# A change to a kernel

A Trainium2 kernel in raw Bass. Each change is traced through the code before it is run; then its result is given, and at the end why.

## The inputs

From the reference program:

~~~python
D_MODEL = 1024
BATCH = 1
SEQ = 256
DEPTH = 1
NSA_HEADS = 8
NSA_KV_GROUPS = 2
NSA_HEAD_DIM = 64
NSA_WIDTH = NSA_HEADS * NSA_HEAD_DIM
NSA_KV_WIDTH = NSA_KV_GROUPS * NSA_HEAD_DIM
CMP_LEN = 32
CMP_STRIDE = 16
CMP_HIDDEN = 256
SEL_BLOCK = 64
SEL_TOPN = 16
WINDOW = 512
Q_BLOCK = 128
ROPE_THETA = 500000.0
ROPE_DIM = NSA_HEAD_DIM // 4
RET_HEADS = 4
RET_QK_DIM = 128
RET_V_DIM = 256
RET_QK_WIDTH = RET_HEADS * RET_QK_DIM
RET_V_WIDTH = RET_HEADS * RET_V_DIM
RET_CHUNK = 128
RET_ROPE_BASE = 10000.0
RMS_EPS = 1e-6
GN_EPS = 1e-6
PROJ_SIZES = (
    NSA_WIDTH,
    NSA_KV_WIDTH,
    NSA_KV_WIDTH,
    NSA_KV_WIDTH,
    NSA_KV_WIDTH,
    NSA_KV_WIDTH,
    NSA_KV_WIDTH,
    NSA_HEADS * 3,
    NSA_WIDTH,
    RET_QK_WIDTH,
    RET_QK_WIDTH,
    RET_V_WIDTH,
    RET_V_WIDTH,
    D_MODEL,
    D_MODEL,
)
PROJ_TOTAL = sum(PROJ_SIZES)
N_MEM = 256
SSD_EXPAND = 2
D_INNER = SSD_EXPAND * D_MODEL
SSD_HEAD_DIM = 64
SSD_HEADS = D_INNER // SSD_HEAD_DIM
def setup_inputs(seed=0):
    out = dict(first_inputs(seed))
    for name, value in second_inputs(seed + 1).items():
        if name != "x":
            out[name + "_2"] = value
    return out
def setup_inputs(seed=0):
    import zlib
    import numpy as np
    out = dict(_drawn_inputs(seed))
    spreads = {}
    factors = {'b_nsa_gate': 3.271,
     'cmp_pe_k': 8.0,
     'cmp_pe_v': 6.053,
     'norm_mix_2': 2.699,
     'conv_b_2': 3.283,
     'ssd_norm_2': 3.26,
     'q_a_norm_2': 8.0,
     'kv_a_norm_2': 6.017,
     'norm_xattn_2': 8.0,
     'norm_mem_2': 8.0,
     'b_router_group_2': 29.56,
     'b_router_expert_2': 34.92,
     'norm_final_2': 7.885,
     'd_skip_2': 3.025,
     'norm_moe_2': 8.0}
    for name, (base, spread) in spreads.items():
        noise = np.random.default_rng([zlib.crc32(name.encode()), seed]).standard_normal(out[name].shape)
        drawn = base * np.exp(spread * noise) if base else spread * noise
        out[name] = jnp.asarray(drawn.astype(out[name].dtype))
    for name, factor in factors.items():
        out[name] = (out[name] * factor).astype(out[name].dtype)
    return out
~~~

## The kernel

This version passes the check below. Parts that the changes do not touch are left out, as marked.

~~~python
import numpy as np
import concourse.bass as bass
from concourse import mybir
from contextlib import ExitStack
P, TT, S, DM = 128, 2, 256, 1024
UW = 2048
NRAW, NSPL = 3, 3
NSHARE = 21
EPS = 1e-6
TWO_PI = 6.283185307179586
PI_PARTS = (6.28125, 1.93500518798828125e-3, 3.019916050561733e-7)
NEXP = 32
TS = 32
# ... lines 14 to 34 left out
    def add(name, src, rows, cols, nk=4):
        for i, k0 in enumerate(range(0, rows // P, nk)):
# ... lines 37 to 99 left out
def bank_plan(units):
    G, W, O, ends = [], [], [], {}
    def gemm(name, jobs=None):
        jobs = jobs or [(name, 0), (name, 1)]
        G.extend(jobs)
        ends[jobs[-1]] = max(i for i, u in enumerate(units) if u[0] == name)
# ... lines 106 to 126 left out
    gemm("pa")
    gemm("pb")
    gemm("xbc0")
    for i in range(3):
        gemm(f"wq{i}")
    gemm("kn", [("kn", j) for j in range(4)])
    gemm("vv", [("vv", j) for j in range(4)])
    for n in ("xbc1", "xbc2", "xbc3", "xbc4", "xbc5", "gm0", "gm1"):
        gemm(n)
    G += [("om", j) for j in range(4)]
    for n in ("ym0", "ym1", "z0", "z1", "z2", "z3"):
        gemm(n)
    G += [("y", 0), ("y", 1)]
    gemm("gs0")
    G += [("y", 2), ("y", 3)]
    gemm("gs1")
# ... lines 143 to 149 stand in the diff
    for n in ("xv1", "xq0", "xq1", "xo0", "xo1"):
        gemm(n)
    G += [("m", j) for j in range(4)]
    gemm("rt", [("rt", 0)])
    W += [("kT", 0), ("Sc", 0), ("Tc", 0)]
    W += [("S", 0)]
    for u in range(16):
        W += [("S", u + 1)] * (u < 15) + [("T", u)]
    O += [("Oc", 0), ("Oc", 1)] + [("O", q) for q in range(4)]
    for h in range(4):
        W += [("QK", h), ("A", h)]
        O += [("R", h)]
    W += [("ya1", 0), ("ya1", 1)]
    ends[("ya1", 1)] = max(i for i, u in enumerate(units) if u[0] == "ya1")
    W += [("mem", j) for j in range(3)] + [("xk0", 0), ("xk0", 1)]
    ends[("xk0", 1)] = max(i for i, u in enumerate(units) if u[0] == "xk0")
    O += [("mem", 3)]
    W += [("qa", 0), ("qa", 1), ("ck", 0), ("kp", 0), ("mQ", 0), ("mS", 0)]
    for u in range(16):
        if u % 2 == 0 and u < 14:
            W += [("mQ", u // 2 + 1)]
        W += [("mS", u + 1)] * (u < 15) + [("mT", u)]
    O += [("mO", q) for q in range(4)]
    W += [("acum", 0), ("Bt", 0), ("CB", 0), ("CB", 1)]
    W += [("xt", i) for i in range(8)]
    for i in range(8):
# ... lines 176 to 181 stand in the diff
    counts = [0] * 8
    for pool, banks in ((G, (0, 1, 2, 3)), (W, (4, 5, 6)), (O, (7,))):
        for i, j in enumerate(pool):
            b = banks[i % len(banks)]
# ... lines 186 to 192 stand in the diff
    return jobs, total
def program(nc, x_d, mem_d, pos_d, cst_d, sml_d, dec_d, npost_d, nfin_d, w_d, ew_d, out_d):
    f32, f32r, bf16, i32 = mybir.dt.float32, mybir.dt.float32r, mybir.dt.bfloat16, mybir.dt.int32
    ACT, ALU, AX = mybir.ActivationFunctionType, mybir.AluOpType, mybir.AxisListType
    units = unit_plan()
    NU = len(units)
    WIDTH = [u[4] * len(u[5]) for u in units]
    UNIT = {}
    for i, u in enumerate(units):
        UNIT.setdefault(u[0], []).append(i)
    JOBS, TOTAL = bank_plan(units)
# ... lines 204 to 209 left out
    with ctx:
# ... lines 211 to 216 left out
        KB = 1024
# ... lines 218 to 221 left out
        xhi = at("xhi", o, [P, 16, S], f32r); o += 16 * KB
        xlo = at("xlo", o, [P, 16, S], f32r); o += 16 * KB
# ... lines 224 to 238 left out
        C = lambda n: sub(CONST, cst, n)
        D = lambda n: sub(SMALL, sml, n)
        ident, tri, stri, ones = C("ident"), C("tri"), C("stri"), C("ones")
        a = A
        xn = at("xn", a, [P, TT, DM])
# ... lines 244 to 246 left out
        mbT = at("mbT", a, [P, 8, S])
        a += 10432
        qk = at("qk", a, [P, TT, DM])
        mThi = at("mThi", a, [P, 8, S], f32r)
        a += 8 * KB
        vr = at("vr", a, [P, TT, DM])
        mTlo = at("mTlo", a, [P, 8, S], f32r)
        a += 8 * KB
        znT = at("znT", a, [P, 4, S])
# ... lines 256 to 260 left out
        maT = at("maT", a, [P, 8, S])
# ... lines 262 to 279 left out
        pT = at("pT", a, [P, 2, 512])
        cs = at("cs", a + 2 * KB, [P, 16, 15])
        a += 4 * KB
        tmp = at("tmp", a, [P, 2, 512])
# ... lines 284 to 294 left out
        ymT = at("ymT", a, [P, 8, S])
        a += 8 * KB
        xbc = at("xbc", a, [P, 24, S])
        gsT = at("gsT", a, [P, 8, S])
# ... lines 299 to 323 left out
        yt = at("yt", b0 + 26 * KB, [P, 2, 512])
        m2hi = at("m2hi", b0, [P, 8, S], f32r)
        m2lo = at("m2lo", b0 + 8 * KB, [P, 8, S], f32r)
# ... lines 327 to 370 left out
        xb = at("xb", base + 32 * KB, [P, 3, TT, DM], bf16)
        nfin = at("nfin", base + 32 * KB, [P, DM])
        negid = negb
# ... lines 374 to 389 left out
        ps = [ctx.enter_context(nc.psum_tensor(f"ps{i}", [P, 512], f32)) for i in range(8)]
        sems = {}
        def sem(name):
            if name not in sems:
                sems[name] = ctx.enter_context(nc.semaphore(name))
            return sems[name]
# ... lines 396 to 399 left out
        bank_done = [sem(f"bank_done{i}") for i in range(8)]
        def pj(job):
            return ps[JOBS[job][0]]
        def wait_full(eng, job):
            b, _, full, end, _ = JOBS[job]
            if end is not None:
                eng.wait_ge(weights_used, end + 1)
            else:
                eng.wait_ge(bank_full[b], full + 1)
        def wait_done(eng, job):
            b, k = JOBS[job][:2]
# ... lines 411 to 425 stand in the diff
        @block.sync
        def _(sp):
            further = {}
            for t in range(TT):
                sp.dma_start(x[:, t, :], x_d[:, t, :]).then_inc(sem(f"x{t}_loaded"), 16)
            sp.dma_start(cst[:, 0:P], cst_d[:, 0:P]).then_inc(sem("ident_loaded"), 16)
            sp.dma_start(raw[:, 0, :], w_d[0]).then_inc(raw_loaded[0], 16)
            sp.dma_start(sml[:, :], sml_d).then_inc(sem("sml_loaded"), 16)
            sp.dma_start(cst[:, P:], cst_d[:, P:]).then_inc(sem("cst_loaded"), 16)
            sp.dma_start(posi[:, :], pos_d).then_inc(sem("pos_loaded"), 16)
            for n in range(1, NRAW):
                sp.dma_start(raw[:, n, :], w_d[n]).then_inc(raw_loaded[n], 16)
            for n in range(NRAW, NSHARE + NRAW):
                sp.wait_ge(lo_ready, n + 1 - NRAW)
                sp.wait_ge(lo_shared, n + 1 - NRAW)
                sp.dma_start(raw[:, n % NRAW, :], w_d[n]).then_inc(raw_loaded[n % NRAW], 16)
            free = UNIT["wp1"][-1]
            with sp.Fori(NSHARE // NRAW + 1, free // NRAW) as i:
                for j in range(NRAW):
                    sp.wait_ge(lo_ready, i * NRAW + (j + 1 - NRAW))
                    sp.dma_start(raw[:, j, :], w_d[bass.ds(i * NRAW + j, 1), :, :].rearrange("u p n -> (u p) n")).then_inc(raw_loaded[j], 16)
            def expert_unit(n):
# ... lines 448 to 450 left out
                if n == 0:
                    sp.wait_ge(weights_used, free + 1)
                if 7 <= n < 10:
                    sp.wait_ge(lo_ready, NU - 9 + n)
                if n == 10:
                    sp.wait_ge(weights_used, NU - 1)
                if n == 15:
                    sp.wait_ge(weights_used, NU)
                if n == 19:
                    sp.wait_ge(sem("residual_in"), 1)
                    sp.wait_ge(sem("mn_ready"), 2)
                if n >= NRING:
                    held, which_part, _ = RING[n - NRING]
                    sp.wait_ge(sem(("first_used", "gu_full", "y_full")[which_part]), held + 1)
                dst = ring[n % NRING]
                if kind == "e":
                    sp.dma_start(dst, ew_d[3 * k + part]).then_inc(ring_loaded[n % NRING], 16)
                    return
                if part == 0:
                    sp.wait_ge(sem("over_ready"), 1)
                    which = sp.value_load(overi[0:1, 0, k:k + 1], min_val=0, max_val=NEXP - 1)
                    more = sp.value_load(overi[0:1, 1, k:k + 1], min_val=0, max_val=1)
                    further[k] = (which, more)
                which, more = further[k]
                sp.dma_start(dst, ew_d[bass.ds(which * 3 + part, 1), :, :].rearrange("u p n -> (u p) n"), cond=more > 0).then_inc(ring_loaded[n % NRING], 16)
            asked = 0
            for n in range(free // NRAW * NRAW, NU):
                sp.wait_ge(lo_ready, n + 1 - NRAW)
                sp.dma_start(raw[:, n % NRAW, :], w_d[n]).then_inc(raw_loaded[n % NRAW], 16)
# ... lines 480 to 484 left out
            sp.wait_ge(sem("out_ready"), 1)
            sp.dma_start(out_d[:, 0, 0:512], outp[:, 0, 0:512]).then_inc(sem("out_stored"), 16)
            sp.wait_ge(sem("last_ready"), 1)
            sp.dma_start(out_d[:, 1, 0:512], outp[:, 1, 0:512]).then_inc(sem("out_stored"), 16)
            sp.wait_ge(sem("out_ready"), 2)
            sp.dma_start(out_d[:, 0, 512:1024], outp[:, 0, 512:1024]).then_inc(sem("out_stored"), 16)
        @block.gpsimd
        def _(pool):
            def lo(n, width):
# ... lines 494 to 501 left out
            pool.wait_ge(sem("mn_ready"), 2)
            nc.gpsimd.iota(islot[:, :], [[0, 2], [1, 2 * TS]], base=0, channel_multiplier=0, allow_small_or_imprecise_dtypes=True).then_inc(sem("islot_ready"), 1)
        @block.scalar
        def _(act):
            made = [0]
            def hi_upto(last):
                while made[0] <= min(last, NU - 1):
# ... lines 509 to 513 left out
                    act.activation(whi[:, n % NSPL, 0:w], raw[:, n % NRAW, 0:w], ACT.Copy).then_inc(hi_ready, 1)
# ... lines 515 to 555 left out
            act.activation(xchi[:, :, :, :], xcf[:, :, :, :], ACT.Copy).then_inc(sem("xchi_ready"), 1)
# ... lines 557 to 585 left out
                exps("S", u, pr[:, u % 2, :], SUMS, P)
# ... lines 587 to 604 left out
            wait_done(act, ("on", 1))
# ... lines 606 to 609 left out
            for j in range(4):
                act.wait_ge(sem("or_gated"), j + 1)
                act.activation(xhi[:, 2 * j:2 * j + 2, :], pj(("or", j))[:, :].rearrange("p (c s) -> p c s", s=S), ACT.Copy).then_inc(sem("or_hi"), 1)
# ... lines 613 to 619 left out
            for t in range(TT):
                k = STAT["mem"] + RSTD + t
                act.activation((mem0, mem1)[t][:, :], (mem0, mem1)[t][:, :], ACT.Copy, scale=stat[:, k:k + 1]).then_inc(sem("memn_ready"), 1)
# ... lines 623 to 638 left out
            for t in range(TT):
                for i in range(2):
# ... lines 641 to 643 left out
                    act.activation(xn[:, t, d], x[:, t, d], ACT.Square, accum_out=stat[:, k:k + 1]).then_inc(sem("squares_u"), 1)
# ... lines 645 to 684 left out
            for i in range(3):
                hi_upto(UNIT[f"wq{i}"][0] + 2)
                for t in range(TT):
                    wait_full(act, (f"wq{i}", t))
                    act.activation(qm[:, t, 512 * i:512 * i + 512], pj((f"wq{i}", t))[:, :], ACT.Copy, scale=96 ** -0.5).then_inc(sem("q_copied"), 1)
# ... lines 690 to 747 left out
            def y_square(i):
# ... lines 749 to 752 left out
                act.activation(yt[:, 1, :], zt[:, t, 512 * g:512 * g + 512], ACT.Square, accum_out=stat[:, STAT["y"] + i:STAT["y"] + i + 1]).then_inc(sem("squares_y"), 1)
# ... lines 754 to 777 left out
            act.wait_ge(weights_used, UNIT["ys1"][-1] + 1)
# ... lines 779 to 782 left out
            for t in range(TT):
                hi_upto(UNIT["wp1"][1] + 1 + t)
                wait_done(act, ("wp1", t))
                act.activation(xn[:, t, :], x[:, t, :], ACT.Square, accum_out=stat[:, STAT["h"] + t:STAT["h"] + t + 1]).then_inc(sem("squares_h"), 1)
# ... lines 787 to 799 left out
            def cross_hi(h):
                wait_full(act, ("xO", h))
                act.activation(xhi[:, 8 + 2 * h:10 + 2 * h, :], pj(("xO", h))[:, :].rearrange("p (c s) -> p c s", s=S), ACT.Copy).then_inc(sem("xhi_ready"), 1)
# ... lines 803 to 817 left out
            hi_upto(UNIT["xo1"][1] + 1)
            def first_part(t):
                act.wait_ge(weights_used, NU - 1)
# ... lines 821 to 829 stand in the diff
                wait_done(act, ("xo1", t))
                act.activation(xn[:, t, :], x[:, t, :], ACT.Square, accum_out=stat[:, STAT["m"] + t:STAT["m"] + t + 1]).then_inc(sem("squares_m"), 1)
                if t == 0:
                    first_part(0)
            hi_upto(UNIT["xo1"][1] + 2)
# ... lines 835 to 842 stand in the diff
            act.activation(rtl[:, 2, 0:8], rtl[:, 2, 0:8], ACT.Exp).then_inc(sem("router_exp"), 1)
            act.wait_ge(sem("router_arg"), 2)
            act.activation(rtl[:, 2, 8:10], rtl[:, 2, 8:10], ACT.Exp).then_inc(sem("router_exp"), 1)
            def silu(j):
                act.wait_ge(sem("gu_full"), j + 1)
                act.activation(sg[0:2 * TS, :], ps[0][0:2 * TS, 0:256], ACT.Silu).then_inc(sem("silu_ready"), 1)
            def y_hi(j):
                act.wait_ge(sem("y_full"), j + 1)
                w = wslot[:, PLACE[j]:PLACE[j] + 1]
                if j == NT - 1:
                    act.activation(y_last[:, :], ps[3][:, :], ACT.Copy, scale=w).then_inc(sem("y_hi_ready"), 1)
                    return
                act.activation(yhl[:, 0, :], ps[3][:, :], ACT.Copy, scale=w)
                act.activation(yhl[:, 1, :], ps[3][:, :], ACT.Copy, scale=w).then_inc(sem("y_hi_ready"), 1)
            for j in range(NT):
# ... lines 858 to 864 left out
                if j == 0:
                    copy(("pT", 0), posT[:, :])
                    wait_done(act, ("ws", 0))
                if j == NT - 2:
                    for h in range(2):
                        act.wait_ge(sem("nfin_full"), h + 1)
                        act.activation(nfin[:, 512 * h:512 * h + 512], ps[1 + h][:, :], ACT.Copy).then_inc(sem("nfin_ready"), 1)
                y_hi(j)
            junk = (outp[:, 0, 0:512], outp[:, 0, 512:1024], posT[:, :], own[:, :])
            for k in range(4):
# ... lines 875 to 877 left out
                act.activation(junk[k], ps[4 + k][:, :], ACT.Square, accum_out=stat[:, STAT["f"] + k:STAT["f"] + k + 1]).then_inc(sem("squares_f"), 1)
# ... lines 879 to 881 left out
            for i in range(2):
                d = slice(512 * i, 512 * i + 512)
                act.activation(outp[:, 1, d], outp[:, 1, d], ACT.Copy, scale=stat[:, STAT["f"] + RSTD + 1:STAT["f"] + RSTD + 2]).then_inc(sem("last_ready"), 1)
# ... lines 885 to 888 left out
        def _(dve):
# ... lines 890 to 892 left out
            def do(ins):
                steps[0] += 1
                ins.then_inc(sem("dve_step"), 1)
            def sync():
                dve.wait_ge(sem("dve_step"), steps[0])
# ... lines 898 to 918 left out
            def norm_tile(name, src, dst, ready, t):
# ... lines 920 to 922 left out
                v.tensor_scalar(dst[:, t, :], src[:, t, :], col(k), None, ALU.mult).then_inc(sem(ready), 1)
# ... lines 924 to 942 left out
            def rotate(x1, x2, cos, sin, t4, ready, nth=1):
# ... lines 944 to 949 left out
                v.tensor_tensor(x2, t4[2], t4[3], ALU.add).then_inc(sem(ready), 1)
                sync()
                dve.wait_ge(sem(ready), nth)
# ... lines 953 to 968 left out
            v.tensor_copy(identb[:, :], ident).then_inc(sem("masks_ready"), 1)
            v.tensor_copy(negb[:, :], C("negmask")).then_inc(sem("masks_ready"), 1)
            dve.wait_ge(sem("masks_ready"), 2)
            v.tensor_tensor(C("negmask"), tri, ident, ALU.subtract).then_inc(sem("masks_ready"), 1)
# ... lines 973 to 1043 left out
            v.tensor_tensor(xclo[:, :, :, :], xcf[:, :, :, :], xchi[:, :, :, :].bitcast(f32), ALU.subtract).then_inc(sem("xclo_ready"), 1)
# ... lines 1045 to 1081 left out
            v.tensor_tensor(cs[:, :, :], cs[:, :, :], col(CMAX, 16).unsqueeze(2).to_broadcast([P, 16, 15]), ALU.subtract).then_inc(sem("cmp_scores"), 1)
# ... lines 1083 to 1101 left out
            def attention_out(q):
# ... lines 1103 to 1117 left out
                for t in range(TT):
                    d = oacc[:, t, 64 * h0:64 * h0 + 256]
                    v.tensor_tensor(d, d, tmp[:, t, 0:256], ALU.add).then_inc(sem("oacc_added"), 1)
# ... lines 1121 to 1126 left out
            for u in range(16):
                if u < 15:
                    maxima(("S", u + 1), P, u + 1)
                copy(("T", u), pT[:, u % 2, 0:384], cols=slice(0, 384))
# ... lines 1131 to 1135 left out
                        wait_done(dve, (n, t))
                    rotate(qkh[:, t, :, 0:64], qkh[:, t, :, 64:128], rc[:, t, :].unsqueeze(1).to_broadcast([P, 8, 64]),
                           rs_[:, t, :].unsqueeze(1).to_broadcast([P, 8, 64]),
                           [ropetmp[:, k, :].rearrange("p (h d) -> p h d", d=64) for k in range(4)], "qk_rotated", t + 1)
# ... lines 1140 to 1157 stand in the diff
                release(v.tensor_tensor(pT[:, h % 2, S:S + P], pj(("A", h))[:, S:S + P], decay[:, h, 0:P], ALU.mult), ("A", h))
                wait_full(dve, ("R", h))
                for t in range(TT):
                    do(v.bn_stats(tmp[:, 0, 8 * t:8 * t + 6], pj(("R", h))[:, t * S:t * S + S]))
                sync()
                for t in range(TT):
                    do(v.bn_aggr(tmp[:, 0, 16 + 2 * t:18 + 2 * t], tmp[:, 0, 8 * t:8 * t + 6]))
                sync()
                inverse_roots(*((tmp[:, 0, 20 + t:21 + t], tmp[:, 0, 17 + 2 * t:18 + 2 * t], 1.0) for t in range(TT)))
                for t in range(TT):
                    ins = v.tensor_scalar(xn[:, t, h * S:h * S + S], pj(("R", h))[:, t * S:t * S + S],
                                          tmp[:, 0, 16 + 2 * t:17 + 2 * t], tmp[:, 0, 20 + t:21 + t], ALU.subtract, ALU.mult)
                release(ins, ("R", h))
            def gate_branch(name, i, gate):
                for j in range(2):
                    job = (f"{name}{i}", j)
                    wait_full(dve, job)
                    d = gate[:, 4 * i + 2 * j:4 * i + 2 * j + 2, :]
                    release(v.scalar_tensor_tensor(d, d, 1.0, pj(job)[:, :].rearrange("p (c s) -> p c s", s=S), ALU.add, ALU.mult), job)
            gate_branch("ya", 0, maT)
            def gate_rows(j):
                wait_full(dve, ("or", j))
                rows = pj(("or", j))[:, :].rearrange("p (c s) -> p c s", s=S)
                v.scalar_tensor_tensor(rows, rows, 0.5, zrT[:, 2 * j:2 * j + 2, :], ALU.mult, ALU.mult).then_inc(sem("or_gated"), 1)
            def low_rows(j):
                dve.wait_ge(sem("or_gated"), j + 1)
                dve.wait_ge(sem("or_hi"), j + 1)
                d = slice(2 * j, 2 * j + 2)
                release(v.tensor_tensor(xlo[:, d, :], pj(("or", j))[:, :].rearrange("p (c s) -> p c s", s=S), xhi[:, d, :].bitcast(f32), ALU.subtract), ("or", j))
# ... lines 1187 to 1190 left out
                low_rows(j)
            gate_branch("ya", 1, maT)
            dve.wait_ge(sem("squares_mem"), 2)
            rstd("mem", 2, DM)
# ... lines 1195 to 1209 stand in the diff
            def post_gain(t, i):
                dve.wait_ge(sem("squares_post"), 2 * t + i + 1)
                w = pj((f"wo{i}", t))[:, :]
# ... lines 1213 to 1226 left out
            def scaled(t):
                for i in range(2):
                    wait_done(dve, (f"wo{i}", t))
                v.tensor_scalar(xn[:, t, :], x[:, t, :], col(STAT["u"] + RSTD + t), None, ALU.mult).then_inc(sem("un_ready"), 1)
# ... lines 1231 to 1419 left out
            for i in range(8):
# ... lines 1421 to 1449 left out
                y3 = yt[:, 0, :].rearrange("p (h d) -> p h d", d=64)
# ... lines 1451 to 1453 left out
                release(v.tensor_tensor(yt[:, 0, :], yt[:, 0, :], pj(("Y", i))[:, :], ALU.add), ("Y", i))
                wait_done(dve, ("Y", i))
                if t == 1:
                    wait_done(dve, ("off", g))
                    do(v.tensor_tensor(yt[:, 0, :], yt[:, 0, :], carried[:, :], ALU.add))
                    sync()
                d = zt[:, t, 512 * g:512 * g + 512]
                v.scalar_tensor_tensor(d, yt[:, 0, :], 0.5, d, ALU.mult, ALU.mult).then_inc(sem("y_gated"), 1)
                if i in (0, 2):
                    z_silu(1 + i // 2)
# ... lines 1464 to 1482 stand in the diff
                        job = (f"{name}{i}", t)
                        wait_full(dve, job)
                        d = x[:, t, 512 * i:512 * i + 512]
# ... lines 1486 to 1488 left out
                    norm_tile(norm_name, x, xn, ready, t)
# ... lines 1490 to 1532 left out
            wait_full(dve, ("rtt", 0))
            for t in range(TT):
                k = STAT["m"] + RSTD + t
                ins = v.scalar_tensor_tensor(R3(0, 36)[:, t, :], pj(("rtt", 0))[:, 64 * t:64 * t + 36], col(k), D("b_rt"), ALU.mult, ALU.add)
            release(ins, ("rtt", 0))
            v.tensor_scalar(xn[:, 1, :], x[:, 1, :], col(STAT["m"] + RSTD + 1), None, ALU.mult).then_inc(sem("mn_ready"), 1)
            wait_done(dve, ("rtt", 0))
# ... lines 1540 to 1556 left out
            v.tensor_tensor(rtl[:, 2, 0:8].rearrange("p (t w) -> p t w", t=TT), R3(0, 4), col(G0, 2).unsqueeze(2).to_broadcast([P, TT, 4]), ALU.subtract).then_inc(sem("router_arg"), 1)
# ... lines 1558 to 1570 left out
            v.tensor_tensor(rtl[:, 2, 8:10], col(E2, 2), col(E1, 2), ALU.subtract).then_inc(sem("router_arg"), 1)
# ... lines 1572 to 1581 left out
            def rows_out(g, half):
                dve.wait_ge(sem("gathered"), 2 * g + half + 1)
# ... lines 1584 to 1586 left out
            wait_full(dve, ("ds", 0))
            release(v.tensor_tensor(prod[:, :, :, :].rearrange("p c t e -> p c (t e)"), oh[:, :, :, :].rearrange("p c t e -> p c (t e)"),
                                    pj(("ds", 0))[:, 0:64].unsqueeze(1).to_broadcast([P, 2, 64]), ALU.mult), ("ds", 0))
            wait_done(dve, ("ds", 0))
# ... lines 1591 to 1600 left out
            wait_full(dve, ("cn", 0))
            release(v.tensor_copy(cnt, pj(("cn", 0))[0:32, 0:P]), ("cn", 0))
            wait_done(dve, ("cn", 0))
# ... lines 1604 to 1612 left out
            wait_full(dve, ("od", 0))
            release(v.tensor_copy(tally[:, :, :], pj(("od", 0))[:, 0:64].rearrange("p (a e) -> p a e", a=2)), ("od", 0))
            wait_done(dve, ("od", 0))
# ... lines 1616 to 1636 left out
            def gate(j):
                dve.wait_ge(sem("silu_ready"), j + 1)
                v.tensor_tensor(ac, sg[0:2 * TS, :], ps[0][2 * TS:4 * TS, 0:256], ALU.mult).then_inc(sem("gated"), 1)
            def act_copy(j):
                dve.wait_ge(sem("aT_full"), j + 1)
                v.tensor_copy(aT, ps[0][:, 256:256 + 4 * TS]).then_inc(sem("aT_ready"), 1)
# ... lines 1643 to 1646 left out
            def y_lo(j):
                dve.wait_ge(sem("y_hi_ready"), j + 1)
                for b in range(2):
                    mine, other = slice(2 * TS * b, 2 * TS * b + 2 * TS), slice(2 * TS * (1 - b), 2 * TS * (1 - b) + 2 * TS)
# ... lines 1651 to 1691 left out
            for j in range(NT):
# ... lines 1693 to 1698 left out
                if j == 0:
                    slot_weights()
                    wait_full(dve, ("ws", 0))
                    release(v.tensor_copy(wslot[:, :], pj(("ws", 0))[:, 0:NPAIR]), ("ws", 0))
                    wait_done(dve, ("ws", 0))
                    wait_done(dve, ("pT", 0))
# ... lines 1705 to 1712 left out
            for i in range(2):
                d = slice(512 * i, 512 * i + 512)
                v.tensor_tensor(outp[:, 1, d], ps[6 + i][:, :], nfin[:, d], ALU.mult).then_inc(sem("gained"), 1)
# ... lines 1716 to 1739 left out
        def _(pe):
            mm = nc.tensor.matmul
            def begin(job):
                b, k = JOBS[job][:2]
                if k:
                    pe.wait_ge(bank_done[b], k)
            def end(ins, job):
                assert JOBS[job][3] is None
                ins.then_inc(bank_full[JOBS[job][0]], 1)
# ... lines 1749 to 1800 left out
            def gemm(name, kind, hi, lo, k0=0, kt=8, after=None):
                for part in range(len(UNIT[name])):
                    kind(name, part, hi, lo, k0, kt, after)
# ... lines 1804 to 1817 left out
            def transposes(name, nct, src, ready=None, count=0):
                if nct == 8 and ready:
                    for t in range(TT):
                        pe.wait_ge(sem(ready), count - 1 + t)
# ... lines 1822 to 1829 left out
                if ready:
                    pe.wait_ge(sem(ready), count)
# ... lines 1832 to 1965 left out
            for h in range(4):
                if h == 0:
                    fm("mb0", 0, xhi, xlo, cols=(0, 1))
                    transposes("on", 4, tiles(oacc), "oacc_added", 8)
                    fm("mb0", 0, xhi, xlo, cols=(2, 3))
                else:
                    fm(f"mb{h // 2}", h % 2, xhi, xlo)
# ... lines 1973 to 1980 left out
                begin(("R", h))
                b, at_ = pj(("R", h)), pT[:, h % 2, :]
                v0, v1 = vr[:, 0, h * S:h * S + S], vr[:, 1, h * S:h * S + S]
# ... lines 1984 to 1990 stand in the diff
            gemm("ya1", fm, xhi, xlo, 8, 4)
            gemm("yb0", fm, xhi, xlo, after="or")
# ... lines 1993 to 2002 stand in the diff
            transposes("u", 8, tiles(xn), "un_ready", 2)
            fm("xk0", 1, xhi, xlo, 8, cols=(2, 3))
            gemm("pa", tm, xhi, xlo, after="u")
            gemm("pb", tm, xhi, xlo)
# ... lines 2007 to 2012 left out
            for i in range(3):
                gemm(f"wq{i}", tm, xhi, xlo, 8, 3, None if i else "qa")
# ... lines 2015 to 2142 left out
            def ssd_out(i, g):
                fm(f"ys{i}", g, xhi, xlo, 8 if g < 2 else -8, 16, None if i else "y")
            ssd_out(0, 0)
            ssd_out(0, 1)
# ... lines 2147 to 2156 stand in the diff
            gemm("xv0", tm, xhi, xlo, 8)
            transposes("h", 8, tiles(xn), "hn_ready", 2)
            gemm("xv1", tm, xhi, xlo, 8)
            gemm("xq0", fm, xhi, xlo, after="h")
# ... lines 2161 to 2209 left out
            for t in range(TT):
                for i in range(2):
                    wait_done(pe, (f"xo{i}", t))
                for c in range(8):
# ... lines 2214 to 2216 left out
                    ins = nc.tensor.transpose(pj(job)[:, c % 2 * S + t * P:c % 2 * S + t * P + P], x[:, t, c * P:c * P + P], ident)
                    if t == 1 and c % 2:
                        end(ins, job)
            def keep_clock(n, bank=7):
                for _ in range(n):
                    mm(ps[bank][:, :], ident, cst[:, 0:512], start=True, stop=True)
            pe.wait_ge(bank_done[7], TOTAL[7])
# ... lines 2224 to 2226 left out
            for k in range(8):
                o_ = pj(("rt", 0))[0:36, 0:S]
                tile_wait("m", True, k)
                mm(o_, wh[:, k, :], xhi[:, k, :], start=k == 0, stop=False)
# ... lines 2231 to 2244 stand in the diff
                ins = nc.tensor.transpose(pj(("rtt", 0))[:, 64 * t:64 * t + 36], lgt[:, t * P:t * P + P], ident[0:36, 0:36])
            end(ins, ("rtt", 0))
# ... lines 2247 to 2273 stand in the diff
                for k in range(4 * half, 4 * half + 4):
                    for t in range(TT):
                        for part in range(3):
                            ins = mm(out[:, 4 * TS * (k % 4):4 * TS * (k % 4) + 4 * TS], xb[:, part, t, k * P:k * P + P], pick[:, g % 2, t, :],
                                     start=t == part == 0, stop=t == 1 and part == 2)
                ins.then_inc(sem("gathered"), 1)
            begin(("ds", 0))
# ... lines 2281 to 2291 stand in the diff
            begin(("od", 0))
            for k, m in enumerate((before, ident)):
                ins = mm(pj(("od", 0))[:, 32 * k:32 * k + 32], flt, m[0:32, 0:32], start=k == 0, stop=k == 1, skip_group_check=True)
            end(ins, ("od", 0))
            def code_rows():
                pe.wait_ge(sem("diag_ready"), 1)
                begin(("pT", 0))
                for i in range(4):
                    ins = mm(pj(("pT", 0))[:, i * P:i * P + P], ones, diag[:, i, :], start=i == 0, stop=i == 3, skip_group_check=True)
                end(ins, ("pT", 0))
            def weights_of_slots():
                pe.wait_ge(sem("which_ready"), 2)
                begin(("ws", 0))
                for i in range(4):
                    ins = mm(pj(("ws", 0))[:, 0:NPAIR], which_slot[:, i, :], which_pair[:, i, :], start=i == 0, stop=i == 3)
                end(ins, ("ws", 0))
# ... lines 2308 to 2311 left out
            def act_transposed(j):
                pe.wait_ge(sem("gated"), j + 1)
                for f in range(2):
# ... lines 2315 to 2320 stand in the diff
                        pe.wait_ge(sem("nfin_ready"), 1)
                        keep_clock(3, 1)
                    wt = [unit(j, part, u) for u in range(2)]
                    for k in range(4):
                        first, last = part == k == 0, part == 1 and k == 3
                        for u in range(2):
                            for h in range(2):
                                q = TS * (2 * h + u)
                                s = 2 * TS * (j % 2) + TS * u
                                ins = mm(ps[0][q:q + TS, 0:256], xw[:, j // 2 % 2, 4 * part + k, s:s + TS], wt[u][:, k, 256 * h:256 * h + 256], start=first, stop=last)
# ... lines 2331 to 2340 left out
            def down(j):
                if j == 0:
                    wait_done(pe, ("pT", 0))
# ... lines 2344 to 2367 left out
            def combine_last():
                pe.wait_ge(sem("owners_ready"), NT)
                pe.wait_ge(sem("y_hi_ready"), NT)
                for t in range(TT):
                    for h in range(2):
                        rows = slice(2 * TS * h, 2 * TS * h + 2 * TS)
                        mm(ps[4 + 2 * t + h][:, :], sT[rows, (NT - 1) % 2, t * P:t * P + P].bitcast(f32), y_last[rows, :], start=False, stop=True).then_inc(sem("sum_ready"), 1)
# ... lines 2375 to 2420 left out
def laid_out(inputs):
# ... lines 2422 to 2424 left out
    units = unit_plan()
# ... lines 2426 to 2478 left out
~~~

## The check

Each version is built for the chip and then run in the instruction-level simulator with its race detector on. The run must end, and the outputs must be finite and agree with the reference within bounds. A version can fail by a data race, a semaphore race, a deadlock, NaN or inf, wrong values, a read of memory that it has not written, or a refusal by the build. The simulator fills memory that was never written with NaN and refuses most reads of bytes that still belong to an earlier tile. The race detector takes semaphore waits and drains, with what follows from them, as order. Queue order serves between TensorE's matmuls and transposes, except in the row-tile case below; on another engine it does not order a compute instruction's write after an earlier compute instruction's read, whatever the distance. It also counts as data races, when nothing orders them, two engines on one PSUM bank and 32-partition quadrant, reads included; two matmuls from different row tiles of one tiling mode into one bank and quadrant; and two Pool instructions in which different Q7 cores both read or both write the same 16 partitions, the cores being counted from each operand's start partition. A wait on an engine's compute instruction covers its earlier compute instructions. Most reads of SBUF or PSUM bytes last written under another tensor's name are refused, padding included.

## Change 1, to the kernel above

~~~diff
--- before.py
+++ after.py
@@ -143,7 +143,6 @@
     G += [("y", 4), ("y", 5)]
     gemm("ys0")
     G += [("y", 6), ("y", 7)]
-    gemm("ys1")
     for n in ("wp0", "wp1", "xk1", "xv0"):
         gemm(n)
     G += [("h", j) for j in range(4)]
@@ -176,6 +175,8 @@
         W += [("seg", 2 * i), ("seg", 2 * i + 1)]
         W += [("state" if i % 2 == 0 else "off", i // 2)]
         O += [("Y", i)]
+    W += [("ys1", 0), ("ys1", 1)]
+    ends[("ys1", 1)] = max(i for i, u in enumerate(units) if u[0] == "ys1")
     W += [("xS", 0), ("xT", 0), ("xS", 1), ("xT", 1), ("xS", 2), ("xS", 3), ("xT", 2), ("xT", 3)]
     O += [("xO", h) for h in range(4)]
     jobs = {}
@@ -186,7 +187,7 @@
             full = None if j in ends else counts[b]
             counts[b] += j not in ends
             jobs[j] = (b, i // len(banks), full, ends.get(j), i)
-    for j, b in (("rtt", 2), ("ds", 3), ("cn", 2), ("od", 3), ("pT", 3), ("ws", 2)):
+    for j, b in (("rtt", 2), ("ds", 0), ("cn", 0), ("od", 3), ("pT", 3), ("ws", 2)):
         jobs[j, 0] = (b, sum(1 for m in jobs.values() if m[0] == b), counts[b], None, 0)
         counts[b] += 1
     total = [sum(1 for j in jobs.values() if j[0] == b) for b in range(8)]
@@ -411,15 +412,6 @@
             eng.wait_ge(bank_done[b], k + 1)
         def release(ins, job):
             ins.then_inc(bank_done[JOBS[job][0]], 1)
-        def halves(v, do, sync, buf, hi, lo, k0, ready):
-            for j in range(2):
-                b3 = buf[:, j, :].rearrange("p (c s) -> p c s", s=S)
-                do(v.tensor_scalar(hi[:, k0 + 2 * j:k0 + 2 * j + 2, :], b3, 0.5, None, ALU.mult))
-            sync()
-            for j in range(2):
-                b3 = buf[:, j, :].rearrange("p (c s) -> p c s", s=S)
-                d = slice(k0 + 2 * j, k0 + 2 * j + 2)
-                v.scalar_tensor_tensor(lo[:, d, :], b3, 0.5, hi[:, d, :].bitcast(f32), ALU.mult, ALU.subtract).then_inc(sem(ready), 1)
         MLA_FILL = [n for name in ("xbc1", "xbc2", "xbc3", "xbc4", "xbc5", "gm0", "gm1") for n in UNIT[name]]
         block = ctx.enter_context(nc.Block())
         ring_loaded = [sem(f"ring_loaded{i}") for i in range(NRING)]
@@ -821,9 +813,9 @@
                 act.wait_ge(sem("mn_ready"), t + 1)
                 act.activation(xb[:, 0, t, :], xn[:, t, :], ACT.Copy).then_inc(sem("first_part"), 1)
             def next_part(k, t):
-                act.wait_ge(sem("rest_full"), 2 * t + k)
+                act.wait_ge(sem("rest_full"), {(1, 0): 1, (2, 0): 2, (1, 1): 3, (2, 1): 4}[k, t])
                 for h in range(2):
-                    ins = act.activation(xb[:, k, t, 512 * h:512 * h + 512], ps[h][:, :], ACT.Copy)
+                    ins = act.activation(xb[:, k, t, 512 * h:512 * h + 512], ps[2 * t + h][:, :], ACT.Copy)
                 ins.then_inc(sem("next_part"), 1)
             act.activation(negid[:, :], ident, ACT.Copy, scale=-1.0)
             for t in range(TT):
@@ -835,8 +827,8 @@
             hi_parts("m", 8, 0, D("g_moe"))
             copy(("rt", 0), lgt[:, :], rows=slice(0, 36), cols=slice(0, S))
             next_part(1, 0)
+            first_part(1)
             next_part(2, 0)
-            first_part(1)
             next_part(1, 1)
             next_part(2, 1)
             act.wait_ge(sem("router_arg"), 1)
@@ -1140,18 +1132,33 @@
                 if u % 4 == 0 and u:
                     attention_out(u // 4 - 1)
             attention_out(3)
-            def gated_parts(job, gate, k0, full, ready):
+            def gated_parts(job, gate, k0):
                 wait_full(dve, job)
-                buf = full.rearrange("p (c s) -> p c s", s=S)
-                release(v.scalar_tensor_tensor(buf, pj(job)[:, :].rearrange("p (c s) -> p c s", s=S), 0.5, gate, ALU.mult, ALU.mult), job)
-                wait_done(dve, job)
-                do(v.tensor_copy(xhi[:, k0:k0 + 2, :], buf))
-                sync()
-                v.tensor_tensor(xlo[:, k0:k0 + 2, :], buf, xhi[:, k0:k0 + 2, :].bitcast(f32), ALU.subtract).then_inc(sem(ready), 1)
+                rows = pj(job)[:, :].rearrange("p (c s) -> p c s", s=S)
+                do(v.scalar_tensor_tensor(rows, rows, 0.5, gate, ALU.mult, ALU.mult))
+                sync()
+                do(v.tensor_copy(xhi[:, k0:k0 + 2, :], rows))
+                sync()
+                release(v.tensor_tensor(xlo[:, k0:k0 + 2, :], rows, xhi[:, k0:k0 + 2, :].bitcast(f32), ALU.subtract), job)
+            def merged_parts(name, i, gate, other, hi, lo):
+                jobs = [(f"{name}{i}", j) for j in range(2)]
+                rows = [pj(job)[:, :].rearrange("p (c s) -> p c s", s=S) for job in jobs]
+                tiles_ = [slice(4 * i + 2 * j, 4 * i + 2 * j + 2) for j in range(2)]
+                for j in range(2):
+                    wait_full(dve, jobs[j])
+                    do(v.scalar_tensor_tensor(rows[j], gate[:, tiles_[j], :], 1.0, rows[j], ALU.add, ALU.mult))
+                sync()
+                for j in range(2):
+                    do(v.tensor_tensor(rows[j], rows[j], other[:, tiles_[j], :], ALU.add))
+                sync()
+                for j in range(2):
+                    do(v.tensor_scalar(hi[:, tiles_[j], :], rows[j], 0.5, None, ALU.mult))
+                sync()
+                for j in range(2):
+                    release(v.scalar_tensor_tensor(lo[:, tiles_[j], :], rows[j], 0.5, hi[:, tiles_[j], :].bitcast(f32), ALU.mult, ALU.subtract), jobs[j])
             dve.wait_ge(sem("decay_loaded"), 16)
             for j in range(2):
-                gated_parts(("on", j), znT[:, 2 * j:2 * j + 2, :], 8 + 2 * j, tmp[:, j, :], "on_parts")
-            dve.wait_ge(sem("on_parts"), 2)
+                gated_parts(("on", j), znT[:, 2 * j:2 * j + 2, :], 8 + 2 * j)
             for h in range(4):
                 wait_full(dve, ("A", h))
                 v.tensor_tensor(pT[:, h % 2, 0:S], pj(("A", h))[:, 0:S], decay[:, h, :], ALU.mult)
@@ -1195,15 +1202,10 @@
             k = STAT["mem"] + RSTD
             v.tensor_copy(col(k, 2), col(k, 2)).then_inc(sem("mem_roots"), 1)
             for i in range(2):
-                gate_branch("yb", i, mbT)
                 for j in range(2):
                     wait_done(dve, (f"ya{i}", j))
-                    wait_done(dve, (f"yb{i}", j))
-                for j in range(2):
-                    d = slice(4 * i + 2 * j, 4 * i + 2 * j + 2)
-                    do(v.tensor_tensor(mbT[:, d, :], mbT[:, d, :], maT[:, d, :], ALU.add))
-                sync()
-                halves(v, do, sync, mbT[:, 4 * i:4 * i + 4, :].rearrange("p (j c) s -> p j (c s)", j=2), mThi, mTlo, 4 * i, "mT_parts")
+                    wait_done(dve, (f"mb{i}", j))
+                merged_parts("yb", i, mbT, maT, mThi, mTlo)
             lo_parts("mem", 8, 8, D("g_mem"))
             k = STAT["post"]
             dve.wait_ge(sem("npost_loaded"), 16)
@@ -1464,19 +1466,10 @@
             y_norm(3)
             y_lo(3)
             for i in range(2):
-                if i:
-                    dve.wait_ge(sem("m2_parts"), 2)
                 for j in range(2):
-                    job = (f"ys{i}", j)
-                    wait_full(dve, job)
                     wait_done(dve, (f"gs{i}", j))
-                    c = 4 * i + 2 * j
-                    b3 = yt[:, j, :].rearrange("p (c s) -> p c s", s=S)
-                    release(v.scalar_tensor_tensor(b3, gsT[:, c:c + 2, :], 1.0, pj(job)[:, :].rearrange("p (c s) -> p c s", s=S), ALU.add, ALU.mult), job)
-                    wait_done(dve, job)
-                    do(v.tensor_tensor(b3, b3, ymT[:, c:c + 2, :], ALU.add))
-                sync()
-                halves(v, do, sync, yt, m2hi, m2lo, 4 * i, "m2_parts")
+                    wait_done(dve, (f"ym{i}", j))
+                merged_parts("ys", i, gsT, ymT, m2hi, m2lo)
             def residual(name, norm_name, ready):
                 for t in range(TT):
                     for i in range(2):
@@ -1984,7 +1977,8 @@
                 mm(b[:, 0:S], at_[:, 0:P], v0, start=True, stop=True)
                 mm(b[:, S:2 * S], at_[:, P:S], v0, start=True, stop=False)
                 end(mm(b[:, S:2 * S], at_[:, S:S + P], v1, start=False, stop=True), ("R", h))
-            pe.wait_ge(sem("on_parts"), 2)
+            for j in range(2):
+                wait_done(pe, ("on", j))
             gemm("ya0", fm, xhi, xlo, 8, 4)
             wait_done(pe, ("R", 3))
             transposes("or", 8, tiles(xn))
@@ -1993,10 +1987,12 @@
             pe.wait_ge(sem("memn_ready"), 2)
             transposes("mem", 8, lambda t, c: (mem0, mem1)[t][:, c * P:c * P + P])
             gemm("yb1", fm, xhi, xlo)
-            pe.wait_ge(sem("mT_parts"), 2)
+            for j in range(2):
+                wait_done(pe, ("yb0", j))
             tm("wo0", 0, mThi, mTlo)
             tm("wo1", 0, mThi, mTlo)
-            pe.wait_ge(sem("mT_parts"), 4)
+            for j in range(2):
+                wait_done(pe, ("yb1", j))
             pair_ends("wo0", "wo1", mThi, mTlo)
             fm("xk0", 0, xhi, xlo, 8, after="mem")
             fm("xk0", 1, xhi, xlo, 8, after="mem", cols=(0, 1))
@@ -2147,10 +2143,12 @@
             y_transposed(3)
             for i, g in ((0, 2), (0, 3), (1, 0), (1, 1), (1, 2), (1, 3)):
                 ssd_out(i, g)
-            pe.wait_ge(sem("m2_parts"), 2)
+            for j in range(2):
+                wait_done(pe, ("ys0", j))
             tm("wp0", 0, m2hi, m2lo)
             tm("wp1", 0, m2hi, m2lo)
-            pe.wait_ge(sem("m2_parts"), 4)
+            for j in range(2):
+                wait_done(pe, ("ys1", j))
             pair_ends("wp0", "wp1", m2hi, m2lo)
             pe.wait_ge(sem("mem_back"), 32)
             gemm("xk1", fm, xhi, xlo, 8)
@@ -2231,14 +2229,13 @@
                 mm(o_, wl[:, k, :], xhi[:, k, :], start=False, stop=False)
                 ins = mm(o_, wh[:, k, :], xlo[:, k, :], start=False, stop=k == 7)
             ins.then_inc(weights_used, 1)
-            def residual_in():
-                for b in range(4, 8):
+            def residual_in(t):
+                for b in (4 + 2 * t, 5 + 2 * t):
                     pe.wait_ge(bank_done[b], TOTAL[b])
-                for t in range(TT):
-                    for h in range(2):
-                        ins = mm(ps[4 + 2 * t + h][:, :], ident, x[:, t, 512 * h:512 * h + 512], start=True, stop=False)
+                for h in range(2):
+                    ins = mm(ps[4 + 2 * t + h][:, :], ident, x[:, t, 512 * h:512 * h + 512], start=True, stop=False)
                 ins.then_inc(sem("residual_in"), 1)
-            residual_in()
+            residual_in(0)
             begin(("rtt", 0))
             wait_done(pe, ("rt", 0))
             for t in range(TT):
@@ -2247,27 +2244,29 @@
             def rest(k, t):
                 if k == 1:
                     pe.wait_ge(sem("first_part"), t + 1)
-                if t + k > 1:
-                    pe.wait_ge(sem("next_part"), 2 * t + k - 1)
+                else:
+                    pe.wait_ge(sem("next_part"), 1 + 2 * t)
                 for h in range(2):
                     if k == 1:
-                        mm(ps[h][:, :], ident, xn[:, t, 512 * h:512 * h + 512], start=True, stop=False)
-                    ins = mm(ps[h][:, :], negid[:, :], xb[:, k - 1, t, 512 * h:512 * h + 512], start=False, stop=True, skip_group_check=k > 1)
+                        mm(ps[2 * t + h][:, :], ident, xn[:, t, 512 * h:512 * h + 512], start=True, stop=False)
+                    ins = mm(ps[2 * t + h][:, :], negid[:, :], xb[:, k - 1, t, 512 * h:512 * h + 512], start=False, stop=True, skip_group_check=k > 1)
                 ins.then_inc(sem("rest_full"), 1)
-            for b in range(2):
-                pe.wait_ge(bank_done[b], TOTAL[b])
+            pe.wait_ge(bank_done[0], JOBS[("ds", 0)][1])
+            pe.wait_ge(bank_done[1], TOTAL[1])
             rest(1, 0)
+            residual_in(1)
             rest(2, 0)
+            wait_done(pe, ("rtt", 0))
+            pe.wait_ge(bank_done[3], JOBS[("od", 0)][1])
             rest(1, 1)
             pe.wait_ge(sem("pairs_ready"), 1)
+            pe.wait_ge(sem("next_part"), 2)
             pe.wait_ge(sem("masks_ready"), 3)
             before = C("negmask")
             def gather(g, half):
                 pe.wait_ge(sem("pick_ready"), g + 1)
                 if g == 0:
                     pe.wait_ge(sem("next_part"), 2 * TT)
-                    if half:
-                        wait_done(pe, ("cn", 0))
                 if g == half == 1:
                     wait_done(pe, ("ws", 0))
                 out = ps[1 + half]
@@ -2281,11 +2280,11 @@
             b = pj(("ds", 0))
             mm(b[:, 0:64], before, msum[:, :, :].rearrange("p t e -> p (t e)"), start=True, stop=False, skip_group_check=True)
             end(mm(b[:, 32:64], ones, msum[:, 0, :], start=False, stop=True, skip_group_check=True), ("ds", 0))
+            rest(2, 1)
             begin(("cn", 0))
             for t in range(TT):
                 ins = mm(pj(("cn", 0))[0:32, 0:P], msum[:, t, :], ones, start=t == 0, stop=t == 1)
             end(ins, ("cn", 0))
-            rest(2, 1)
             gather(0, 0)
             gather(0, 1)
             pe.wait_ge(sem("more_ready"), 1)
@@ -2315,6 +2314,8 @@
                     ins = nc.tensor.transpose(ps[0][:, 256 + 2 * TS * f:256 + 2 * TS * f + 2 * TS], ac[:, f * P:f * P + P], ident[0:2 * TS, 0:2 * TS])
                 ins.then_inc(sem("aT_full"), 1)
             def gate_up(j):
+                if j == 0:
+                    wait_done(pe, ("cn", 0))
                 for part in range(2):
                     pe.wait_ge(sem("rows_ready"), 2 * (j // 2) + part + 1)
                     if j == NT - 1 and part:
~~~

### Trace

1. Hunks in order.
- `bank_plan`: `ys1` leaves pool G for pool W, after the `seg`/`state`/`off` jobs, and its `ends` entry is now set there. `ds` and `cn` move to bank 0.
- `halves` is dropped.
- `next_part`: a map of `rest_full` counts, and banks `2 * t + h`. ScalarE now runs `first_part(1)` before `next_part(2, 0)`.
- `gated_parts` works in PSUM; `merged_parts` is new; the `on_parts`, `mT_parts` and `m2_parts` waits become bank waits.
- `yb` and `ys` go through `merged_parts`.
- PE: `residual_in` is split per t; `rest` uses banks 0 to 3; `rest(2, 1)` precedes `cn`; `gate_up(0)` waits for `cn`.

2. Does moving `ys1` break bank order? Pool G now runs `ys0` (2 jobs), `y` 6 and 7, then `wp0` and `wp1` (4 jobs). With four banks, the `wp` jobs land on the banks of `ys0` 0 and 1 and `y` 6 and 7. PE runs `wait_done(pe, ("ys0", j))` before `tm("wp0", 0, ...)`, and DVE finishes `ys0` without needing any `wp` work. In W, `ys1` follows `off` and precedes `xS`, which agrees with PE's `ssd_out(1, ...)` coming before the cross attention. `wait_full` for `("ys1", 1)` uses `weights_used`, because `ends[("ys1", 1)]` is set as it is for `ya1`. Whether part 0 has its own entry depends on line 106 onward, which is left out; the `ya1` and `xk0` lines take the same form. Nothing here stalls.

3. `gated_parts`: `do(v.scalar_tensor_tensor(rows, rows, 0.5, gate, ...))`, `sync()`, `do(v.tensor_copy(xhi...))`, `sync()`, then `release(v.tensor_tensor(xlo...))`. Each instruction has one PSUM input (`rows`) and one SBUF input, within the Trainium skill's limit of one PSUM tensor input for VectorE, and the PSUM writes are fp32. Each dependent read has a `dve_step` wait. PE's `wait_done(pe, ("on", j))` sees the xlo release, which follows a wait on the xhi write.
Is the later write of `tmp` by `bn_stats` still ordered after its old readers in `attention_out`? The `sync()` waits here are on later DVE instructions, and a wait on an engine's compute instruction covers its earlier compute instructions. That is closed.

4. `merged_parts`: two jobs sit in two banks, with syncs between the four stages and two releases at the end. For i = 0 the tiles are 0:2 and 2:4; for i = 1 they are 4:6 and 6:8, which fills the 8 tiles. The values are ((gate+1)·rows + other)·0.5, as before. The inputs `maT`, `mbT`, `gsT` and `ymT` are covered by `wait_done` on `ya`, `mb`, `gs` and `ym`; the writers of `mbT` and `gsT` stand in left-out lines. PE waits for both jobs of each half before reading hi and lo.

5. The rest chain. PE issues `rest(1,0)`, `residual_in(1)`, `rest(2,0)`, `rest(1,1)`, then `ds`, then `rest(2,1)`, so `rest_full` becomes 1, 2, 3, 4, matching the map (1,0):1, (2,0):2, (1,1):3, (2,1):4. `next_part` waits on PE are 1 for `rest(2,0)`, 2 before `ds`, 3 for `rest(2,1)`.
Could ScalarE's earlier `first_part(1)` close a cycle? It needs `mn_ready` 2, which DVE raises after the `rtt` release; `rtt` transposes precede `rest(1,0)` on PE. No cycle. ScalarE reaches the `router_exp` work only after `rest(2,1)`, which follows `pairs_ready`; the prior version also had `rest(2, 1)` after the `pairs_ready` wait, and the makers of `pairs_ready` are left out, so this hunk adds no such dependence.

6. Banks in this stretch. `rest(1,0)` opens with `bank_done[0]` at the count before `ds` and `bank_done[1]` at its total. `rest(1,1)` takes banks 2 and 3 after `wait_done(pe, ("rtt", 0))` and `bank_done[3]` at the count before `od`. `ds` writes bank 0 after `next_part` 2, so ScalarE's last read of bank 0 is over. `cn` begins after `ds` is released. `gather` writes banks 1 and 2 after `next_part` 4. `gate_up(0)` waits for `cn` before writing `ps[0]`. These close.

7. `residual_in`. Formerly one increment followed all four matmuls reading `x`. Now each call ends `ins.then_inc(sem("residual_in"), 1)`: value 1 after `x[:, 0, ...]` only, value 2 after `x[:, 1, ...]`. Who waits? In `expert_unit`:
`if n == 19: sp.wait_ge(sem("residual_in"), 1)` and `sp.wait_ge(sem("mn_ready"), 2)`. The diff leaves that threshold at 1.
What does the wait protect? The only SBUF data that `residual_in` reads is `x` (besides `ident`), and `mn_ready` 2 marks DVE's last printed read of `x`, `v.tensor_scalar(xn[:, 1, :], x[:, 1, :], ...)`. Both waits together guard an overwrite of `x` by ring load 19. An expert unit as read by `wt[u][:, k, 256 * h:256 * h + 256]` has 4·512 elements per partition, the 2048 elements of `x` over both t. The ring's address table is left out, but the two guards point to `x` whole.

8. Does something else order load 19 after `residual_in(1)`? Trace SP: load 15 waits `weights_used` at NU, raised by the last `rt` matmul, before `residual_in(0)`. Load 19 then needs `residual_in` ≥ 1, raised before the `rtt` transposes, and `mn_ready` ≥ 2, raised by DVE after `rtt`. PE at that time may still have `bank_done[0]`, `bank_done[1]` and `rest(1, 0)` ahead of `residual_in(1)`, which also waits for banks 6 and 7.
Could the `if n >= NRING` wait cover it? The guards at n = 0, 7 to 9, 10, 15 and 19 read as first uses of slots, so NRING exceeds 19 and the branch does not apply; its value is left out. `mn_ready` 2 does not cover it, since DVE's release of `rtt` depends only on PE work before `rest(1, 0)`.
So the DMA `sp.dma_start(dst, ew_d[...])` into the bytes of `x[:, 1, :]` is unordered against the PE reads `x[:, t, 512 * h:...]` with t = 1. The overlap depends only on missing waits, so a detector that goes by semaphores reports it on any schedule.

9. Is it a semaphore race as well? Both increments come from PE matmuls in order, and the wait for 1 is met by the first one always. No; it is simply too low.

10. Weighing. The bank moves, merged parts and rest chain close on the printed lines. The fault is the split increment against an unchanged threshold, which lets expert load 19 write `x` while the second residual matmuls may still read it. A stale or overwritten read would also give wrong values, but the unordered access is met first. The remaining doubt is the left-out ring address table. The forecast is a data race.

Verdict before the run: it fails with a data race (chance of passing: 9 in 100).

### Result

The version failed with a data race.

~~~text
RaceCondition: Single-core race (core 0)
WRITE(ring19_173) without proper synchronization with prior op READ(x_54) which is PE instruction #4961, but this WRITE is only synchronized with PE instructions through #4956. The current op is SDMA packets on HWDGE queue of SP (qSPDynamicHW) engines 0,1,2,3,4,5,6,7,8,9,10,11,12,13,14,15 (#137 on engine 0).
Prior Instruction I-11162 :  PE Matmult wait:S[bank_done7]>=27 out=[dt.float32@ps6_set:[[512, 128], [1, 512]]] in=[dt.float32@x_54_set+1024:[[2048, 128], [1, 512]], dt.float32@cst_55_set:[[1063, 128], [1, 128]]] start_tensor_calc=True stop_tensor_calc=False tile_size=(128, 128) tile_position=(0, 0) 
Current Instruction I-343 :  SP DMACopy wait:S[mn_ready]>=2 out=[dt.float32@ring19_173_set:[[2048, 128], [1, 2048]]] in=[dt.float32@in_experts_set+5505024:[[2048, 128], [1, 2048]]] queue=qSPDynamicHW mode=Copy oob_is_err=True cce_op=AluOpType.bypass single_packet=False ant_dge_precooked=True  update:S[ring_loaded19]+=16
~~~

## Trying a fix

Step 7 found this fault: `ring19_173` is load 19, and `x_54_set+1024` into `ps6` is `residual_in(1)`. PE #4961 lies beyond the covered #4956. With one increment per t, the SP wait must count 2; PE queue order makes that cover both calls.

~~~diff
--- before.py
+++ after.py
@@ -450,5 +450,5 @@
                     sp.wait_ge(weights_used, NU)
                 if n == 19:
-                    sp.wait_ge(sem("residual_in"), 1)
+                    sp.wait_ge(sem("residual_in"), 2)
                     sp.wait_ge(sem("mn_ready"), 2)
                 if n >= NRING:
~~~

Count 2 comes from the last matmul that reads `x[:, 1, :]`, so load 19 follows all four residual reads. `residual_in(1)` needs `first_part` and finished banks, none of which appears to need load 19 or later, so no cycle is expected. The remaining risk is a second fault that the race hid, in the moved banks or in left-out lines. The printed bank waits close, so a pass is likely. Chance of passing: 88 in 100.

The patched version passed the check.

The pass confirms that a threshold of 2 cures the race in the simulator; the patched version was not run on a chip. Load 19 needs the order that the wait adds, since it writes the bytes that `residual_in(1)` reads; the loads that SP issues after it wait behind it too. No other wait on `residual_in` is printed. That no bank or `first_part` wait needs load 19 was partly inferred past left-out lines. No run tested the bank moves or merged parts alone.

## Why change 1 failed

The deciding rule is in the code and the message: a wait covers only what precedes the increment it needs. Before the change one increment followed all four matmuls, so 1 was enough. On a chip (not run) the load can overwrite `x[:, 1, :]` before PE reads it; the Trainium skill's page "Trainium Architecture — The Big Picture" calls unsynced concurrent access to the same memory a real hazard.

The trace in hindsight. The forecast was right, by the true cause, in steps 7 and 8. The message settles the doubt left there: load 19 does overlap `x`. Both steps rested on the ring's left-out address table, inferred from the guards and the 2048-element unit; step 8 also inferred that `NRING` exceeds 19. Steps 2, 4 and 5 leaned on left-out lines and said so. The pass of the patched version, with the rest of the change kept, agrees with steps 2 to 6 closing in the simulator. Step 3 has one slip: it gives each instruction of `gated_parts` an SBUF input, but the `tensor_copy` reads only `rows`; its conclusion stands.

To carry over. When one signalled group of reads is split into several calls that each increment the semaphore, recheck the threshold of every wait on that semaphore, above all a DMA that reuses the memory the group reads.
